# A change to a kernel

A Trainium2 kernel in raw Bass. Each change is traced through the code before it is run; then its result is given, and at the end why.

## The inputs

From the reference program:

~~~python
D_MODEL = 1024
BATCH = 1
SEQ = 2048
DEPTH = 1
DEC_BATCH = 8
DEC_SEQ = 16
PAST_LEN = 256
CHUNK = 64
LEFT_CHUNKS = 8
LEFT_CONTEXT = LEFT_CHUNKS * CHUNK
MIX_WIDTH = D_MODEL
HEAD_DIM = 64
ATT_WIDTH = MIX_WIDTH // 2
RWKV_WIDTH = MIX_WIDTH - ATT_WIDTH
ATT_HEADS = ATT_WIDTH // HEAD_DIM
RWKV_HEADS = RWKV_WIDTH // HEAD_DIM
MAX_REL_DIST = 128
DECAY_LORA = 64
ICLR_LORA = 64
RMS_EPS = 1e-6
GN_EPS = 64e-5
ATT_COLS = 4 * ATT_WIDTH
RWKV_SHIFT_COLS = 3 * RWKV_WIDTH + DECAY_LORA + ICLR_LORA
IN_COLS = ATT_COLS + RWKV_SHIFT_COLS + RWKV_WIDTH
kernel_name = 'hymba_chunkattn_rwkv7_stream_step'
F32 = jnp.float32
_drawn_inputs = setup_inputs
def setup_inputs(seed: int = 0) -> dict:
    key = jax.random.key(seed)
    ks = jax.random.split(key, 24)
    n = lambda i, shape: jax.random.normal(ks[i], shape, F32)
    win = min(LEFT_CONTEXT, PAST_LEN)
    return {
        'x_prompt': n(0, (BATCH, SEQ, D_MODEL)),
        'x_sample': n(1, (DEC_BATCH, DEC_SEQ, D_MODEL)),
        'cache_attn_k': n(2, (DEPTH, DEC_BATCH, ATT_HEADS, win, HEAD_DIM)),
        'cache_attn_v': n(3, (DEPTH, DEC_BATCH, ATT_HEADS, win, HEAD_DIM)),
        'state_rwkv_wkv': 0.1 * n(4, (DEPTH, DEC_BATCH, RWKV_HEADS, HEAD_DIM, HEAD_DIM)),
        'state_rwkv_shift': n(5, (DEPTH, DEC_BATCH, 1, RWKV_SHIFT_COLS)),
        'norm_gain': 1.0 + 0.05 * n(6, (DEPTH, D_MODEL)),
        'w_in': n(7, (DEPTH, D_MODEL, IN_COLS)) * D_MODEL ** -0.5,
        'q_norm_gain': 1.0 + 0.05 * n(8, (DEPTH, HEAD_DIM)),
        'k_norm_gain': 1.0 + 0.05 * n(9, (DEPTH, HEAD_DIM)),
        'rel_pos_bias': 0.1 * n(10, (DEPTH, ATT_HEADS, 2 * MAX_REL_DIST + 1)),
        'shift_mix': jax.random.uniform(ks[11], (DEPTH, RWKV_SHIFT_COLS), F32),
        'decay_base': jax.random.uniform(ks[12], (DEPTH, RWKV_WIDTH), F32, -6.0, -1.0),
        'decay_lora_up': 0.1 * n(13, (DEPTH, DECAY_LORA, RWKV_WIDTH)),
        'iclr_base': 0.1 * n(14, (DEPTH, RWKV_WIDTH)),
        'iclr_lora_up': n(15, (DEPTH, ICLR_LORA, RWKV_WIDTH)) * ICLR_LORA ** -0.5,
        'key_remove_scale': 0.85 + 0.05 * n(16, (DEPTH, RWKV_WIDTH)),
        'key_iclr_scale': 1.0 + 0.05 * n(17, (DEPTH, RWKV_WIDTH)),
        'bonus_scale': 0.1 * n(18, (DEPTH, RWKV_HEADS, HEAD_DIM)),
        'out_norm_gain': 1.0 + 0.05 * n(19, (DEPTH, RWKV_WIDTH)),
        'out_norm_bias': 0.01 * n(20, (DEPTH, RWKV_WIDTH)),
        'w_out': n(21, (DEPTH, MIX_WIDTH, D_MODEL)) * MIX_WIDTH ** -0.5,
    }
def setup_inputs(seed=0):
    import zlib
    import numpy as np
    out = dict(_drawn_inputs(seed))
    spreads = {}
    factors = {'q_norm_gain': 8.0, 'rel_pos_bias': 8.0, 'out_norm_gain': 3.085, 'out_norm_bias': 23.124}
    for name, (base, spread) in spreads.items():
        noise = np.random.default_rng([zlib.crc32(name.encode()), seed]).standard_normal(out[name].shape)
        drawn = base * np.exp(spread * noise) if base else spread * noise
        out[name] = __import__('jax').numpy.asarray(drawn.astype(out[name].dtype))
    for name, factor in factors.items():
        out[name] = (out[name] * factor).astype(out[name].dtype)
    return out
~~~

## The kernel

This version passes the check below. Parts that the changes do not touch are left out, as marked.

~~~python
import math
from contextlib import ExitStack
import concourse.bass as bass
from concourse import mybir
F32 = mybir.dt.float32
F32R = mybir.dt.float32r
ACT = mybir.ActivationFunctionType
ALU = mybir.AluOpType
AX_X = mybir.AxisListType.X
P = 128
D = 1024
KT = D // P
HD = 64
H = 8
# ... lines 15 to 38 left out
    return dram.rearrange("b s d -> (b s) d")
def clear_semaphores(nc, held):
    with nc.Block() as block:
        @block.gpsimd
        def _(pool):
            numbers = sorted(sem.num for sem in held)
            first = numbers[0]
            for now, after in zip(numbers, numbers[1:] + [None]):
                if after != now + 1:
                    pool.sem_clear(range(first, now + 1))
                    first = after
SHARED_W = 37376
AT_X, AT_W, AT_XT, AT_RAW, AT_TEMP = 0, 16384, 24576, 28672, 30720
AT_XS0, AT_CONSTS = AT_XT, AT_XT + SHIFT_COLS
AT_XS1, AT_PARAMS, AT_GATE_X = AT_W, AT_W + 2 * D, AT_W + 4 * D
AT_SPARE = AT_W + 4 * D - AW - P
SHIFT_W0, GT = 4, 4
SIZES = (4, 4, 3, 3, 3)
XS_BLOCKS, V_BLOCKS = (0, 1, 2, 3, 4, 5, 6, 7, 12), (8, 9, 10, 11)
XS_TILES = len(XS_BLOCKS)
def shift_units():
    units = []
    for g, n in enumerate(SIZES):
        blocks, values = [(g, c, None) for c in range(XS_TILES)], [(g, None, a) for a in range(n)]
        at = 5 if g == 0 else 0
        units += blocks[:at]
        for i in range(n):
            units += [blocks[at + i], values[i]]
        units += blocks[at + n:]
    return units
SHIFT_UNITS = shift_units()
def shift_stores(j, before):
    return sum(q % 2 == j for q, (g, c, a) in enumerate(SHIFT_UNITS[:before]) if c is not None)
class Shared:
    def __init__(self, nc, ctx):
        self.nc = nc
        self.base = (nc.sbuf_base + 31) // 32 * 32
        ctx.enter_context(nc.sbuf_tensor("slab", [P, SHARED_W], F32))
        def sem(name):
            return ctx.enter_context(nc.semaphore("n_" + name))
        self.shift_w_hi, self.shift_w_lo, self.shift_x_hi, self.shift_x_lo = (sem("shift_" + n) for n in ("w_hi", "w_lo", "x_hi", "x_lo"))
        self.shift_w_loaded, self.shift_x_loaded = [sem(f"shift_w_loaded{i}") for i in range(2)], sem("shift_x_loaded")
        self.xs_loaded, self.params_loaded = [sem(f"xs_loaded{i}") for i in range(2)], sem("params_loaded")
        self.consts_loaded = sem("consts_loaded")
        self.gate_w_loaded, self.gate_x_loaded = [[sem(f"{n}{i}") for i in range(2)] for n in ("gate_w_loaded", "gate_x_loaded")]
        self.gate_w_hi, self.gate_w_lo = sem("gate_w_hi"), sem("gate_w_lo")
        self.gate_x_hi, self.gate_x_lo = sem("gate_x_hi"), sem("gate_x_lo")
        self.out_w_loaded, self.out_w_hi, self.out_w_lo = [sem(f"out_w_loaded{i}") for i in range(4)], sem("out_w_hi"), sem("out_w_lo")
        self.g_loaded, self.o_loaded = [[sem(f"{n}{i}") for i in range(2)] for n in ("g_loaded", "o_loaded")]
        self.z_first_hi, self.z_first_lo = sem("z_first_hi"), sem("z_first_lo")
        self.silu_ready, self.z_ready = sem("silu_ready"), sem("z_ready")
        self.k_stored, self.v_stored, self.new_stored, self.att_stored = (sem(n + "_stored") for n in ("k", "v", "new", "att"))
        self.v_stored_by_token = sem("v_stored_by_token")
        self.xs_stored, self.shift_stored = [sem(f"xs_stored{i}") for i in range(2)], sem("shift_stored")
        self.o_stored, self.wkv_stored, self.y_stored = sem("o_stored"), sem("wkv_stored"), [sem(f"y_stored{i}") for i in range(2)]
        self.raw = [self.place(f"raw{i}", [P, KT, P], AT_RAW + i * D) for i in range(2)]
        self.shift_x = self.place("shift_x", [P, 4, KT, P], AT_XT)
        self.shift_w_first = [self.place("shift_w_" + n, [P, SHIFT_W0, KT, P], AT_W + i * SHIFT_W0 * D, F32R) for i, n in enumerate(("hi", "lo"))]
        self.shift_x_first = [self.place("shift_x_" + n, [P, KT, GT, P], AT_X + (2 * i + 1) * GT * D, F32R) for i, n in enumerate(("hi", "lo"))]
        self.xs = [self.place(f"xs{i}", [P, XS_TILES, P], w) for i, w in enumerate((AT_XS0, AT_XS1))]
        self.consts, self.params = self.place("consts", [P, CONST_W], AT_CONSTS), self.place("params", [P, PARAMS_W], AT_PARAMS)
        self.gate_w = [self.place("gate_w_" + n, [P, 2, KT, AW], AT_X + i * KT * D, F32R) for i, n in enumerate(("hi", "lo"))]
        self.gate_x = [self.place("gate_x_" + n, [P, KT, P], AT_GATE_X + i * D, F32R) for i, n in enumerate(("hi", "lo"))]
        self.out_w = [self.place("out_w_" + n, [P, KT, D], AT_X + i * KT * D, F32R) for i, n in enumerate(("hi", "lo"))]
        self.z_gate, self.z_att, self.z = ([self.place(f"{n}{i}", [P, 2, AW], AT_TEMP + (2 * m + i) * D) for i in range(2)]
                                           for m, n in enumerate(("z_gate", "z_att", "z")))
    def place(self, name, shape, word, dt=F32):
        assert word + math.prod(shape[1:]) <= SHARED_W
        return self.nc.alloc_sbuf_tensor_at(name, shape, dt, offset=self.base + 4 * word)
RING = SLOTS + 1
GAIN_AT, QK_GAIN_AT, FAR_AT, K_GAIN_AT, ATT_CONST_W = 0, KT, KT + 2, KT + 2 + H, KT + 2 + H + HD
def attention_phase(nc, io, shared):
    with ExitStack() as ctx:
        def sb(name, shape, dt=F32):
            return ctx.enter_context(nc.sbuf_tensor("a_" + name, shape, dt))
        held = []
        def sem(name):
            held.append(ctx.enter_context(nc.semaphore("a_" + name)))
            return held[-1]
        def bank(name, n=1):
# ... lines 119 to 124 stand in the diff
            return shared.place("a_" + name, shape, word, dt)
        w_hi, w_lo = (at(n, [P, KT, QKV], AT_X + i * KT * QKV, F32R) for i, n in enumerate(("w_hi", "w_lo")))
        x_tok = at("x", [P, D], AT_XT)
        xT = [at(f"xT{i}", [P, KT, P], word) for i, word in enumerate((AT_RAW, AT_RAW + D, AT_XT + D))]
        x_hi, x_lo = ([sb(f"x_{n}0", [P, KT, P], F32R), at(f"x_{n}1", [P, KT, P], AT_XT + (2 + i) * D, F32R)]
                      for i, n in enumerate(("hi", "lo")))
        stage = at("stage", [P, 3 * QKV], AT_TEMP)
        probs = [stage[:, i * PAIR_W:(i + 1) * PAIR_W].rearrange("p (e w) -> p e w", e=2) for i in range(2)]
        pT = stage[:, 2 * PAIR_W:3 * PAIR_W].rearrange("p (e j n) -> p e j n", e=2, j=SLOTS)
        ident = sb("ident", [P, P])
        consts = sb("consts", [P, ATT_CONST_W])
        gainT, k_gain = consts[:, GAIN_AT:GAIN_AT + KT], consts[:, K_GAIN_AT:K_GAIN_AT + HD]
        old_bias, new_bias = sb("old_bias", [P, H, OLD]), sb("new_bias", [P, H, P])
        qk, qk_sq_out = at("qk", [P, 2, AW], AT_TEMP + 3 * QKV), at("qk_sq", [P, AW], AT_TEMP + 3 * QKV + 2 * AW)
        k_out = sb("k_out", [P, AW])
        qT = [sb("qT0", [P, NP, P]), at("qT1", [P, NP, P], AT_TEMP + 3 * QKV + 3 * AW)]
        rstd, row = sb("rstd", [P, DEC + 1]), sb("row", [P, P])
        kT = sb("kT", [P, NP, RING, P])
        v = sb("v", [P, RING, AW])
        kT_words, v_words = kT[:].rearrange("p c r n -> p (c r n)"), v[:].rearrange("p r n -> p (r n)")
        w_raw = [words[:, i * QKV:(i + 1) * QKV] for words, n in ((stage, 3), (kT_words, 2), (v_words, 2)) for i in range(n)]
        RAWS = len(w_raw)
        oT, o_tok = sb("oT", [P, NP, P]), sb("o", [P, H, HD])
        small = sb("small", [P, 80])
        sumsq, logms, eps = (small[:, i:i + 1] for i in range(3))
        neg_max = [small[:, 4 + 2 * i:6 + 2 * i] for i in range(2)]
        row_sum = [small[:, 8 + 8 * i:16 + 8 * i] for i in range(2)]
        row_inv = small[:, 24:32]
        qk_ss, qk_rstd = small[:, 32:48], small[:, 48:64]
        ps_proj, ps_s, ps_p, ps_turn, ps_out = bank("proj"), bank("s", 3), bank("p", 2), bank("turn"), bank("out")
        ps_old = ps_s[:, 0:2 * OLD].rearrange("p (e n) -> p e n", e=2)
        ps_new = ps_s[:, 2 * OLD:2 * WIN].rearrange("p (e n) -> p e n", e=2)
        ps_newest = ps_s[:, 2 * WIN:2 * WIN + 2 * P].rearrange("p (e n) -> p e n", e=2)
        consts_loaded, bias_loaded, bias_less, bias_ready = sem("consts_loaded"), sem("bias_loaded"), sem("bias_less"), sem("bias_ready")
        ident_zero, ident_ready, eps_ready, mask_zero = sem("ident_zero"), sem("ident_ready"), sem("eps_ready"), sem("mask_zero")
        w_loaded = [sem(f"w_loaded{i}") for i in range(RAWS)]
        w_hi_ready, w_lo_ready = sem("w_hi_ready"), sem("w_lo_ready")
        x_loaded, xT_loaded = sem("x_loaded"), [sem(f"xT_loaded{i}") for i in range(3)]
        x_sumsq, x_logms, x_rstd = sem("x_sumsq"), sem("x_logms"), sem("x_rstd")
        rstd_stored, row_loaded, x_by_row, x_normed, xT_stored = sem("rstd_stored"), sem("row_loaded"), sem("x_by_row"), sem("x_normed"), sem("xT_stored")
        x_hi_ready, x_lo_ready = sem("x_hi_ready"), sem("x_lo_ready")
        proj_ready, proj_read = sem("proj_ready"), sem("proj_read")
        qk_sq, qk_summed, qk_logms = sem("qk_sq"), sem("qk_summed"), sem("qk_logms")
        qk_rstd_ready, qk_scaled, k_kept = sem("qk_rstd"), sem("qk_scaled"), sem("k_kept")
        qk_turned, qkT_ready = sem("qk_turned"), sem("qkT_ready")
        new_biased, old_biased = sem("new_biased"), sem("old_biased")
        new_scored, scored, max_ready = sem("new_scored"), sem("scored"), sem("max_ready")
        p_ready, p_turned, pT_ready, pv_done = sem("p_ready"), sem("p_turned"), sem("pT_ready"), sem("pv_done")
        oT_ready, o_turned = sem("oT_ready"), sem("o_turned")
        inv_ready, out_ready, out_stored = sem("inv_ready"), sem("out_ready"), shared.att_stored
        k_stored, v_stored, new_stored = shared.k_stored, shared.v_stored, shared.new_stored
        xp, xs = rows_of(io["x_prompt"], D), rows_of(io["x_sample"], D)
        ctx.callback(clear_semaphores, nc, held)
        block = ctx.enter_context(nc.Block())
        def x_rows(n):
            return xs if n == DEC else xp[n * P:(n + 1) * P, :]
        def first_slot(t):
            return max(SLOTS - 1 - t, 0)
        def ring(t, j):
            return (t - (SLOTS - 1) + j) % RING
        @block.sync
        def _(sp):
            def load_x(n):
                wait(sp, x_sumsq, n)
                sp.dma_start(x_tok[:], x_rows(n)).then_inc(x_loaded, 16)
            def load_xT(n):
                wait(sp, xT_stored, 16 * (n - 2))
                sp.dma_start(xT[n % 3][:], io["x_T"][n]).then_inc(xT_loaded[n % 3], 16)
            def store_rstd(n):
                sp.wait_ge(x_rstd, n + 1)
                sp.dma_start(io["rstd"][n].rearrange("(p o) -> p o", o=1), rstd[:, n:n + 1]).then_inc(rstd_stored, 16)
            def load_row(n):
                sp.wait_ge(rstd_stored, 16 * (n + 1))
                wait(sp, x_by_row, n)
                sp.dma_start(row[:], io["rstd"][n].rearrange("(o p) -> o p", o=1).broadcast_to([P, P])).then_inc(row_loaded, 16)
            def load_w(k):
                wait(sp, w_lo_ready, k - RAWS + 1)
                sp.dma_start(w_raw[k % RAWS], io["w_in"][0, k * P:(k + 1) * P, 0:QKV]).then_inc(w_loaded[k % RAWS], 16)
            def store_xT(n):
                sp.wait_ge(x_normed, n + 1)
# ... lines 205 to 233 left out
            sp.wait_ge(mask_zero, 1)
            sp.dma_start(old_bias[:, :, FAR:OLD], io["near_bias"][:, :, 0:P]).then_inc(bias_loaded, 16)
# ... lines 236 to 270 left out
        def _(pool):
            nc.gpsimd.memset(ident[:], 0.0).then_inc(ident_zero, 1)
            pool.wait_ge(ident_zero, 1)
            nc.gpsimd.affine_select(out=ident[:], in_=ident[:], compare_op=ALU.not_equal, fill=1.0, base=0,
                                    pattern=[[-1, P]], channel_multiplier=1).then_inc(ident_ready, 1)
            nc.gpsimd.memset(old_bias[:], 0.0).then_inc(mask_zero, 1)
# ... lines 277 to 280 left out
            def norm_x(n):
                pool.wait_ge(row_loaded, 16 * (n + 1))
                pool.wait_ge(x_lo_ready, n + 1)
                by_token = row[:].rearrange("p (o n) -> p o n", o=1).broadcast_to([P, KT, P])
                nc.gpsimd.tensor_tensor(xT[n % 3][:], xT[n % 3][:], by_token, ALU.mult).then_inc(x_by_row, 1)
                pool.wait_ge(x_by_row, n + 1)
                gain = gainT.rearrange("p (k o) -> p k o", o=1).broadcast_to([P, KT, P])
                nc.gpsimd.tensor_tensor(xT[n % 3][:], xT[n % 3][:], gain, ALU.mult).then_inc(x_normed, 1)
            def keep_k(n):
                pool.wait_ge(qk_scaled, 2 * n + 2)
                wait(pool, k_stored, 16 * (n - 12))
                gain = k_gain.rearrange("p (o d) -> p o d", o=1).broadcast_to([P, H, HD])
                nc.gpsimd.tensor_tensor(k_out[:].rearrange("p (h d) -> p h d", h=H),
                                        qk[:, 1, :].rearrange("p (h d) -> p h d", h=H), gain, ALU.mult).then_inc(k_kept, 1)
            pool.wait_ge(mask_zero, 1)
# ... lines 296 to 298 left out
            far = consts[:, FAR_AT:FAR_AT + H].rearrange("p (h o) -> p h o", o=1).broadcast_to([P, H, P])
# ... lines 300 to 305 left out
            nc.gpsimd.tensor_tensor(old_bias[:, :, FAR:OLD], old_bias[:, :, FAR:OLD], far, ALU.subtract).then_inc(bias_less, 1)
            pool.wait_ge(bias_less, 2)
            nc.gpsimd.memset(old_bias[CH:P, :, 0:CH], MASKED).then_inc(bias_ready, 1)
# ... lines 309 to 321 left out
        def _(act):
# ... lines 323 to 364 left out
            def read_qT(n):
                act.wait_ge(qk_turned, 2 * n + 1)
                wait(act, scored, NP * (n - 1))
                nc.scalar.activation(qT[n % 2][:], ps_turn[:].rearrange("p (c n) -> p c n", c=NP), ACT.Copy,
                                     scale=consts[:, QK_GAIN_AT:QK_GAIN_AT + 1]).then_inc(qkT_ready, 1)
            def read_kT(n):
                act.wait_ge(qk_turned, 2 * n + 2)
                wait(act, scored, NP * (n - 1))
                nc.scalar.activation(kT[:, :, n % RING, :], ps_turn[:].rearrange("p (c n) -> p c n", c=NP), ACT.Copy,
# ... lines 374 to 457 left out
        def _(dve):
# ... lines 459 to 471 left out
            def scale_qk(n, g):
                dve.wait_ge(qk_rstd_ready, 2 * n + g + 1)
                r = qk_rstd[:, g * H:(g + 1) * H].rearrange("p (h o) -> p h o", o=1).broadcast_to([P, H, HD])
                x = qk[:, g, :].rearrange("p (h d) -> p h d", h=H)
                nc.vector.tensor_tensor(x, x, r, ALU.mult).then_inc(qk_scaled, 1)
            def bias_and_max(t, c):
# ... lines 478 to 483 left out
                if lo * P < OLD:
                    nc.vector.scalar_tensor_tensor(out=out[:, :, lo * P:OLD], in0=ps_old[:, :, lo * P:OLD], scalar=SCALE,
                                                   in1=old_bias[:, 2 * c:2 * c + 2, lo * P:OLD], op0=ALU.mult,
# ... lines 487 to 494 left out
            def normalise(t):
# ... lines 496 to 498 left out
                inv = row_inv.rearrange("p (h o) -> p h o", o=1).broadcast_to([P, H, HD])
                nc.vector.tensor_tensor(o_tok[:], ps_turn[:].rearrange("p (h d) -> p h d", h=H), inv,
# ... lines 501 to 543 left out
        def _(pe):
# ... lines 545 to 553 left out
                    pe.wait_ge(w_lo_ready, k + 1)
                    for g in range(3):
                        mm = nc.tensor.matmul(ps_s[:, g * 512:(g + 1) * 512], x_hi[0][:, k, :], w_lo[:, k, g * AW:(g + 1) * AW],
                                              start=False, stop=k == KT - 1)
                        if k == KT - 1:
                            mm.then_inc(proj_ready, 1)
            def projection(n):
                for g in range(3):
                    for k in range(KT):
                        for i, (a, w) in enumerate(((x_hi, w_hi), (x_hi, w_lo), (x_lo, w_hi))):
                            if k == 0 and i == 0:
                                if g == 0:
                                    pe.wait_ge(x_hi_ready, n + 1)
                                    pe.wait_ge(x_lo_ready, n + 1)
                                if n > 1 or g > 0:
                                    pe.wait_ge(proj_read, 3 * n + g)
                            mm = nc.tensor.matmul(ps_proj[:], a[n % 2][:, k, :], w[:, k, g * AW:(g + 1) * AW],
                                                  start=(k == 0 and i == 0), stop=(k == KT - 1 and i == 2))
                            if k == KT - 1 and i == 2:
                                mm.then_inc(proj_ready, 1)
                            yield
            def turn_qk(n, g):
                pe.wait_ge(qk_scaled, 2 * n + g + 1)
                wait(pe, qkT_ready, 2 * n + g)
                if g == 0:
                    wait(pe, out_ready, n - 2)
                for c in range(NP):
                    last = nc.tensor.transpose(ps_turn[:, c * P:(c + 1) * P], qk[:, g, c * P:(c + 1) * P], ident[:])
                last.then_inc(qk_turned, 1)
            def scores(t, c):
                s, lo = NP * t + c, first_slot(t)
                if c == 0:
                    pe.wait_ge(qkT_ready, 2 * t + 2)
                    if t == 0:
                        pe.wait_ge(proj_read, 3)
                wait(pe, new_biased, s)
                wait(pe, old_biased, s - NP)
                wait(pe, pT_ready, s - 1)
                def product(e, a, b, out):
                    half, r = slice(e * HD, (e + 1) * HD), ring(t, a)
                    return nc.tensor.matmul(out, qT[t % 2][half, c, :], kT[half, c, r:r + b - a, :].rearrange("p j n -> p (j n)"),
                                            start=True, stop=True)
                product(0, SLOTS - 1, SLOTS, ps_new[:, 0, :]).then_inc(new_scored, 1)
                cut = next((j for j in range(lo + 1, SLOTS - 1) if ring(t, j) == 0), SLOTS - 1)
                for a, b in ((lo, cut), (cut, SLOTS - 1)):
                    for e in (1, 0):
                        if a < b:
                            product(e, a, b, ps_old[:, e, a * P:b * P])
                pe.wait_ge(new_scored, s + 1)
                product(1, SLOTS - 1, SLOTS, ps_new[:, 1, :]).then_inc(scored, 1)
            def turn_probs(t, c):
                s, lo = NP * t + c, first_slot(t)
                pe.wait_ge(p_ready, 2 * s + 2)
                wait(pe, pT_ready, s)
                for e in range(2):
                    for j in range(lo, SLOTS):
                        if j < SLOTS - 1:
                            nc.tensor.transpose(ps_p[:, e * 512 + j * P:e * 512 + (j + 1) * P], probs[s % 2][:, e, j * P:(j + 1) * P], ident[:])
                pe.wait_ge(new_biased, min(s + 2, NP * TILES))
                for e in range(2):
                    last = nc.tensor.transpose(ps_newest[:, e, :], probs[s % 2][:, e, OLD:WIN], ident[:])
                last.then_inc(p_turned, 1)
            def weigh_values(t, c):
                lo = first_slot(t)
                pe.wait_ge(pT_ready, NP * t + c + 1)
                if c == 0:
                    pe.wait_ge(proj_read, 3 * (t + 1))
                    wait(pe, oT_ready, t)
                for j in range(lo, SLOTS):
                    for e in range(2):
                        h = 2 * c + e
                        mm = nc.tensor.matmul(ps_out[e * HD:(e + 1) * HD, c * P:(c + 1) * P],
                                              v[:, ring(t, j), h * HD:(h + 1) * HD], pT[:, e, j, :],
                                              start=(j == lo), stop=(j == SLOTS - 1))
                mm.then_inc(pv_done, 1)
            def turn_o(t):
                pe.wait_ge(oT_ready, t + 1)
                pe.wait_ge(qkT_ready, min(2 * (t + 2), 2 * DEC) + 2)
                wait(pe, out_ready, t if t == TILES - 1 else 0)
                for c in range(NP):
# ... lines 634 to 639 stand in the diff
                for _ in range(n):
                    next(ahead, None)
            fill(3 * KT)
            turn_qk(0, 0)
            turn_qk(0, 1)
            for t in range(TILES):
                if t > 0:
                    ahead = projection(t + 1)
                scores(t, 0)
                if t > 0:
                    weigh_values(t - 1, 2)
                if t > 1:
                    turn_o(t - 2)
                if t > 0:
                    turn_probs(t - 1, 3)
                fill(24 if t > 0 else 12)
                scores(t, 1)
                if t > 0:
                    weigh_values(t - 1, 3)
                turn_probs(t, 0)
                fill(24 if t > 0 else 12)
                scores(t, 2)
                weigh_values(t, 0)
                turn_qk(t + 1, 0)
                turn_probs(t, 1)
                fill(12)
                scores(t, 3)
                weigh_values(t, 1)
                turn_qk(t + 1, 1)
                turn_probs(t, 2)
                fill(12)
            weigh_values(TILES - 1, 2)
            turn_o(TILES - 2)
            turn_probs(TILES - 1, 3)
            weigh_values(TILES - 1, 3)
            turn_o(TILES - 1)
WIDTHS = (4, 8, 16, 32, 64)
def shape_constants():
    import numpy as np
    p = np.arange(P)[:, None]
    c = np.arange(P)[None, :]
    s = p % HD
    t = np.arange(HD)[None, :]
    out = {"ident": p == c, "head_ones": p // HD == c // HD, "head_of": p // HD == np.arange(2)[None, :],
           "stream_of": s // SL == np.arange(NS // 2)[None, :],
           "stream_cols": np.broadcast_to((np.arange(NS // 2)[:, None] == t // SL).reshape(1, -1), (P, NS // 2 * HD)),
           "eye": s == t, "pairs": (s // 2 == t // 2) & (s <= t)}
    for mode, size in (("p", CH), ("s", SL)):
        same = s // size == t // size
        out[f"gram_{mode}"] = np.concatenate([same & (s < t), same & (s <= t)], 1)
        out[f"run_{mode}"] = np.broadcast_to(np.arange(PAIRS * P)[None, :] % size != 0, (P, PAIRS * P))
    out["levels"] = np.concatenate([(s // w == t // w) & (s % w >= w // 2) & (t % w < w // 2) | (s == t)
                                    for w in WIDTHS], 1)
    return {k: np.ascontiguousarray(v, np.float32) for k, v in out.items()}
PARAMS = [(name, PAIRS) for name in ("decay_base", "iclr_base", "key_remove_scale", "key_iclr_scale", "bonus_scale")]
PARAMS += [("lora", AW), ("out_norm", 2 * AW // 2)]
PARAM_AT, PARAMS_W = {}, 0
for _name, _n in PARAMS:
    PARAM_AT[_name] = (PARAMS_W, _n)
    PARAMS_W += _n
CONST_AT, CONST_W = {}, 0
for _name, _v in shape_constants().items():
    CONST_AT[_name] = (CONST_W, _v.shape[1])
    CONST_W += _v.shape[1]
SHIFT_TILES = SHIFT_COLS // P
def rwkv_projection_phase(nc, io, shared):
    with ExitStack() as ctx:
        def sb(name, shape, dt=F32):
            return ctx.enter_context(nc.sbuf_tensor("j_" + name, shape, dt))
        held = []
        def sem(name):
            held.append(ctx.enter_context(nc.semaphore("j_" + name)))
            return held[-1]
        def at(name, shape, word, dt=F32):
            return shared.place("j_" + name, shape, word, dt)
        W_PARTS = ((0, SHIFT_W0, AT_W), (4, 7, AT_TEMP), (7, SHIFT_TILES, None))
        def weights(n, i):
            parts, tensors = [], []
            for a, b, word in W_PARTS:
                size, name = (b - a) * D, f"w_{n}{a}_"
# ... lines 720 to 780 left out
        def _(sp):
# ... lines 782 to 823 left out
            sp.dma_start(v_share[:], io["shift_v"][0:1, :].broadcast_to([P, AW])).then_inc(mix_loaded, 16)
# ... lines 825 to 867 left out
        def _(pool):
# ... lines 869 to 886 left out
        def _(act):
# ... lines 888 to 964 left out
        def _(dve):
# ... lines 966 to 1008 left out
        def _(pe):
# ... lines 1010 to 1035 left out
    while any(a is not None for a in at):
        i = min((a, i) for i, a in enumerate(at) if a is not None)[1]
        at[i] = next(runs[i], None)
def rwkv_phase(nc, io, shared):
    with ExitStack() as ctx:
# ... lines 1041 to 1107 left out
        ps_level, ps_s = ctx.enter_context(nc.psum_tensor("r_ps_level", [P, NCH * 512], F32)), bank("s")
        ps_rhs, ps_y, ps_gate = bank("rhs"), bank("y"), bank("gate")
        def const(name, mode=None):
            at, n = CONST_AT[name if mode is None else f"{name}_{mode}"]
            return consts[:, at:at + n]
        ident = const("ident")
# ... lines 1114 to 1131 left out
        def spread(ap, n):
            return ap.rearrange("p (k o) -> p k o", o=1).broadcast_to([P, ap.shape[1], n])
        def repeated(ap, n):
            return ap.rearrange("p (o w) -> p o w", o=1).broadcast_to([P, n, ap.shape[1]])
# ... lines 1136 to 1159 left out
        job_written, job_read = ({n: sem(f"{n}_{what}") for n in JOBS} for what in ("written", "read"))
# ... lines 1161 to 1272 left out
        def _(sp):
# ... lines 1274 to 1406 left out
        def _(pool):
# ... lines 1408 to 1450 left out
            def back(t, u, mode):
                if mode == "s":
                    streams = const("stream_of").rearrange("p (o b q) -> p o b q", o=1, q=1).broadcast_to([P, PAIRS, NB, HD])
                    def of_streams(x, n):
                        return x[:, units_of(n), :].rearrange("p m (o d) -> p m o d", o=1).broadcast_to([P, PAIRS, NB, HD])
                    for n in range(NCH):
# ... lines 1457 to 1461 left out
                        if n == 1:
# ... lines 1463 to 1467 left out
                            base = gn[:, 1].rearrange("p (o c) d -> p o (c d)", o=1).broadcast_to([P, NCH, PAIRS * HD])
# ... lines 1469 to 1472 left out
            def tail(t, u, mode):
# ... lines 1474 to 1486 left out
                gain, base = (gn[:, j].rearrange("p (o c) d -> p o (c d)", o=1).broadcast_to(both) for j in range(2))
# ... lines 1488 to 1520 left out
        def _(act):
# ... lines 1522 to 1714 left out
        def _(dve):
# ... lines 1716 to 1799 left out
            def decay_state(t, u, n):
                dve.wait_ge(s_added, 2 * t + n + 1)
                nc.vector.tensor_tensor(state[:], state[:], g_last[u][:, :, n:n + 1].broadcast_to([P, PAIRS, HD]),
                                        ALU.mult).then_inc(state_ready, 1)
            def back(t, u, mode):
# ... lines 1805 to 1828 left out
                else:
# ... lines 1830 to 1832 left out
                    stream_cols = const("stream_cols").rearrange("p (o b l) -> p o b l", o=1, b=NB).broadcast_to([P, 2, NB, CH])
                    for n in range(NCH):
# ... lines 1835 to 1837 left out
                        for c in range(PAIRS):
                            src = ar[u][:, c, n].rearrange("p k (o l) -> p k o l", o=1).broadcast_to([P, 2, NB, CH])
                            nc.vector.tensor_tensor(ar_of[:, c], src, stream_cols, ALU.mult).then_inc(ar_masked, 1)
                if mode == "s":
                    need(dve, t, "g_last")
                    dve.wait_ge(states_loaded, 16)
                    for n in range(NCH):
# ... lines 1845 to 1852 left out
                        g_l = g_last[u][:, :, now].rearrange("p c (b o) -> p c b o", o=1).broadcast_to([P, PAIRS, NB, HD])
                        nc.vector.tensor_tensor(states[:, :, now, :], states[:, :, now, :], g_l, ALU.mult).then_inc(dec_state, 1)
            def tail(t, u, mode):
# ... lines 1856 to 1864 left out
                if mode == "s":
# ... lines 1866 to 1868 left out
                    gain = gn[:, 0].rearrange("p (o c) d -> p o (c d)", o=1).broadcast_to([P, NCH, PAIRS * HD])
# ... lines 1870 to 1944 left out
        def _(pe):
            all_units = [(n, c) for n in range(NCH) for c in range(PAIRS)]
            def turn_two(t, name, src, name_swap, src_swap):
                ps, done = free_bank(t, name)
                ps_swap, done_swap = free_bank(t, name_swap)
                for n, c in all_units:
                    for g in range(2):
                        last = nc.tensor.matmul(ps[half(g), cols(n, c)], src[half(g), c, chunk(n)], ident[half(g), half(g)],
                                                start=True, stop=True)
                    for g in range(2):
                        last_swap = nc.tensor.matmul(ps_swap[half(1 - g), cols(n, c)], src_swap[half(g), c, chunk(n)], ident[half(g), half(g)],
# ... lines 1956 to 2175 left out
            def out(t, u, mode):
                def turn(n, i):
# ... lines 2178 to 2182 left out
                    for k in range(4):
                        last = nc.tensor.transpose(ps_job[i][:, k * P:(k + 1) * P],
                                                   z_gate[n][:].rearrange("p g d -> p (g d)")[:, (4 * i + k) * P:(4 * i + k + 1) * P], ident)
# ... lines 2186 to 2203 left out
                def turn_next(i):
# ... lines 2205 to 2209 left out
                    for k in range(4):
                        last = nc.tensor.transpose(ps_job[1][:, k * P:(k + 1) * P],
                                                   z[0][:].rearrange("p g d -> p (g d)")[:, (4 * i + k) * P:(4 * i + k + 1) * P], ident)
# ... lines 2213 to 2224 left out
def output_phase(nc, io, shared):
    with ExitStack() as ctx:
# ... lines 2227 to 2241 left out
        ident = sb("ident", [P, P])
# ... lines 2243 to 2254 left out
        ps_s = ctx.enter_context(nc.psum_tensor("o_ps_s", [P, 512], F32))
# ... lines 2256 to 2275 left out
        def _(sp):
# ... lines 2277 to 2341 left out
        def _(pool):
            nc.gpsimd.memset(ident[:], 0.0).then_inc(ident_zero, 1)
            pool.wait_ge(ident_zero, 1)
            nc.gpsimd.affine_select(out=ident[:], in_=ident[:], compare_op=ALU.not_equal, fill=1.0, base=0,
# ... lines 2346 to 2349 left out
        def _(act):
# ... lines 2351 to 2375 left out
        def _(dve):
# ... lines 2377 to 2440 left out
        def _(pe):
            def turn(n):
                pe.wait_ge(z_ready, n + 1)
                wait(pe, z_lo_ready, n - 1)
                for k in range(KT):
                    last = nc.tensor.transpose(ps_zT[:, k * P:(k + 1) * P], z[n % 2][:].rearrange("p g d -> p (g d)")[:, k * P:(k + 1) * P],
                                               ident[:])
# ... lines 2448 to 2467 left out
            def turn_probs(b):
                pe.wait_ge(p_ready, b + 1)
                for s in range(DK + 1):
                    last = nc.tensor.transpose(ps_s[:, s * P:(s + 1) * P], probs[:, s * P:(s + 1) * P], ident[:])
# ... lines 2472 to 2519 left out
def laid_out(inputs):
# ... lines 2521 to 2549 left out
    rows += [np.broadcast_to(table[:, 2 * MAXREL], (P, H)), np.broadcast_to(inputs["k_norm_gain"][0], (P, HD))]
# ... lines 2551 to 2588 left out
~~~

## The check

Each version is built for the chip and then run in the instruction-level simulator with its race detector on. The run must end, and the outputs must be finite and agree with the reference within bounds. A version can fail by a data race, a semaphore race, a deadlock, NaN or inf, wrong values, a read of memory that it has not written, or a refusal by the build. The simulator fills memory that was never written with NaN and refuses most reads of bytes that still belong to an earlier tile.

## Change 1, to the kernel above

~~~diff
--- before.py
+++ after.py
@@ -119,6 +119,7 @@
             return ctx.enter_context(nc.psum_tensor("a_ps_" + name, [P, n * 512], F32))
         QKV = 3 * AW
         NP = 4
+        WARM_UP = 5
         OLD = WIN - P
         PAIR_W = 2 * WIN
         def at(name, shape, word, dt=F32):
@@ -634,6 +635,9 @@
                     last = nc.tensor.transpose(ps_turn[:, c * P:(c + 1) * P], oT[:, c, :], ident[:])
                 last.then_inc(o_turned, 1)
             pe.wait_ge(ident_ready, 1)
+            pe.wait_ge(mask_zero, 1)
+            for _ in range(WARM_UP):
+                nc.tensor.matmul(ps_turn[:], ident[:], old_bias[:, 0, 0:512], start=True, stop=True)
             first_projection()
             ahead = projection(1)
             def fill(n):
~~~

### Trace

1. The diff, hunk by hunk.
   - Hunk 1 adds the Python constant `WARM_UP = 5` in `attention_phase`.
   - Hunk 2, on the PE stream between `pe.wait_ge(ident_ready, 1)` and `first_projection()`, adds a wait `mask_zero >= 1`. It then adds five matmuls that write `ps_turn[:]` (one bank) and read `ident[:]` and `old_bias[:, 0, 0:512]`.

2. Shapes and legality. `ident` is [128, 128] F32 and the moving operand is [128, 512] F32, so the output is [128, 512] F32. `bank` allocates `[P, n * 512]`, so `ps_turn` is one bank of 512 words. The three-bank `ps_s` ends at `2 * WIN + 2 * P`. With 1536 words that gives WIN = 640, and `OLD = WIN - P` = 512. The slice `0:512` is therefore head 0's entire row and stays in bounds. Both operands are F32 in SBUF and the output is in PSUM, which the Trainium skill's PSUM page allows for TensorE. No shape fault.

3. Is every byte written before the read? `ident` is finished by the `affine_select` that increments `ident_ready`, and the PE waits for it. All of `old_bias` is written by `nc.gpsimd.memset(old_bias[:], 0.0).then_inc(mask_zero, 1)`, and the new `pe.wait_ge(mask_zero, 1)` follows that increment. The first read after the wait is defined, so neither NaN nor an unwritten read arises.

4. Can the new wait hang or be met by the wrong increment? The memset follows only `ident_zero` and the `ident` work on Pool, none of which needs the PE. The count is 1, the value that the sync stream and Pool already wait for. `clear_semaphores` is registered before the block is entered, so it runs after the block closes. No cycle or semaphore race appears.

5. The output bank. `ps_turn` is next written by `turn_qk(0, 0)`, on the same engine, and matmuls start and complete in program order by the Trainium skill's TensorE page. The first printed ACT reader, `read_qT(0)`, waits for `qk_turned >= 1`, incremented by the last transpose of that call. That is after the five warm-ups. Each warm-up has `start=True`, and later transposes overwrite the same columns, so no warm-up value survives. The bank is clean.

6. Who writes `old_bias` after `mask_zero`? The sync stream has `sp.wait_ge(mask_zero, 1)` followed by `sp.dma_start(old_bias[:, :, FAR:OLD], io["near_bias"][:, :, 0:P]).then_inc(bias_loaded, 16)`. The source is 128 wide, so OLD − FAR = 128 and FAR = 384. The DMA writes columns 384 to 511 of every head, head 0 included. The warm-up reads head 0, columns 0 to 511. The overlap is 128 columns on all 128 partitions.

7. Does anything order the two? Both sides wait for the same event, `mask_zero = 1`. The warm-ups carry no `then_inc`, so nothing can wait on them directly. A later PE increment could cover them, since matmuls complete in order. The first ones follow `first_projection()`: `proj_ready` at k = 7, then `qk_turned`. The DMA's printed wait is `mask_zero` alone. The sync lines before it are partly left out; the printed helpers wait for `x_sumsq`, `xT_stored`, `x_rstd`, `rstd_stored`, `w_lo_ready` and the like. For the first tile and first weights, these concern loads and their conversion, not PE results. In the other direction, the PE does not wait for `bias_loaded` before the warm-ups. No printed line orders the DMA write with the reads.

8. Does Pool add more? After the load, `tensor_tensor(old_bias[:, :, FAR:OLD], ..., far, ALU.subtract)` rewrites columns 384 to 511 and increments `bias_less`. Then `memset(old_bias[CH:P, :, 0:CH], MASKED)` rewrites columns 0 to 63 of partitions 64 to 127, after a wait for `bias_less >= 2`. Neither printed sequence includes a PE signal. Both overlap the five reads, so they are two further pairs to check.

9. Would values betray it? Warm-up results are discarded, so outputs stay finite and right whichever access wins. The fault is the unordered pair itself, which the race detector reports.

10. Weighing. Operands, the bank, semaphore counts and initialisation all close. What stays open is the write-after-read on `old_bias`: sync's DMA into columns 384:512 against PE reads released by the same `mask_zero`. This rests on printed waits, with a small reserve for the omitted sync lines. The forecast is a data race on `old_bias` in SBUF, met early in the attention phase.

Verdict before the run: it fails with a data race (chance of passing: 4 in 100).

### Result

The version failed with a data race.

~~~text
RaceCondition: Single-core race (core 0)
WRITE(a_old_bias) without proper synchronization with prior op READ(a_old_bias) which is PE instruction #5, but this WRITE is only synchronized with PE instructions through #0. The current op is SDMA packets on HWDGE queue of SP (qSPDynamicHW) engines 0,1,2,3,4,5,6,7,8,9,10,11,12,13,14,15 (#13 on engine 0).
Prior Instruction I-2598 :  PE Matmult out=[dt.float32@a_ps_turn_set:[[512, 128], [1, 512]]] in=[dt.float32@a_old_bias_set:[[4096, 128], [1, 512]], dt.float32@a_ident_set:[[128, 128], [1, 128]]] start_tensor_calc=True stop_tensor_calc=True tile_size=(128, 128) tile_position=(0, 0) 
Current Instruction I-102 :  SP DMACopy wait:S[a_mask_zero]>=1 out=[dt.float32@a_old_bias_set+384:[[4096, 128], [512, 8], [1, 128]]] in=[dt.float32@in_near_bias_set:[[256, 1024], [1, 1], [1, 128]]] queue=qSPDynamicHW mode=Copy oob_is_err=True cce_op=AluOpType.bypass single_packet=False ant_dge_precooked=False  update:S[a_bias_loaded]+=16
~~~

## Trying a fix

Steps 6 and 7 found it: PE #5, `I-2598`, is the fifth warm-up's read; SP's `I-102` writes `a_old_bias` from 384, knowing PE only through #0. A moving operand nobody rewrites, `ident`, also avoids Pool's later writes without delaying the loads.

~~~diff
--- before.py
+++ after.py
@@ -638,5 +638,6 @@
             pe.wait_ge(mask_zero, 1)
             for _ in range(WARM_UP):
-                nc.tensor.matmul(ps_turn[:], ident[:], old_bias[:, 0, 0:512], start=True, stop=True)
+                for c in range(NP):
+                    nc.tensor.matmul(ps_turn[:, c * P:(c + 1) * P], ident[:], ident[:], start=True, stop=True)
             first_projection()
             ahead = projection(1)
~~~

`ident` is complete at `ident_ready`, and no printed line rewrites it in this phase, so neither SP nor Pool conflicts with the warm-ups. Four 128-column products fill the same 512 columns of `ps_turn`, which `turn_qk` overwrites before any printed reader. The retained `mask_zero` wait cannot block and now guards no read. No semaphore count or space changes; the small risk is an omitted use of `ident` or the bank. Chance of passing: 94 in 100.

The patched version passed the check.

The run confirms that the race is gone; the patched version was not run on a chip. The patch cures the fault, turning five 512-column matmuls into twenty of 128. "The retained `mask_zero` wait cannot block" is false: it still holds the PE until Pool's memset, although it cannot hang. A PE increment on the last warm-up, awaited by SP before its DMA and by Pool before its writes, would also do.

## Why change 1 failed

The deciding rule, from the message, is that a write must be synchronized with another engine's prior read of the same bytes. One semaphore value released both the reads and the DMA, and the warm-ups incremented nothing that the DMA could wait for. Before the change these lines were protected because no warm-up read `old_bias`.

On a chip (not run) the outputs should be unharmed. The racing read feeds only `ps_turn`, which `turn_qk(0, 0)` overwrites in all 512 columns before its first printed reader, and a PE read changes nothing in SBUF.

The trace in hindsight. The forecast was right. Steps 6 and 7 decided it, and they hold. The message confirms OLD = 512 (4096 / 8) and FAR = 384, which steps 2 and 6 had derived. Its account of how far the write is synchronized with the PE closes the doubt about the left-out sync lines, which the DMA's own wait list could not do alone.

Whether step 8's two further pairs, Pool's subtraction and its `MASKED` memset against the warm-ups, are unordered rests on left-out Pool lines, and no run names them. The patched version has neither, since its warm-ups read only `ident`. Step 7's account of the first PE increments also rests on a partly left-out `first_projection`. Step 9's view that values stay right was not tested by a run.

To carry over. When a warm-up or other throwaway instruction borrows a buffer as an operand, list every other writer of those bytes and find what orders each one before or after the new read, be it one wait or a chain of them. A wait for the buffer's first fill orders the fill, not the later writes to the buffer, even when the result of the read is discarded.
